# A change to a kernel

A Trainium2 kernel in Tile for eight cores. Each change is traced through the code before it is run; then its result is given, and at the end why.

## The inputs

From the reference program:

~~~python
D_MODEL = 1024
BATCH = 1
SEQ = 1024
DEPTH = 1
CHUNK = 64
Q_BLOCK = 128
PLE_DIM = 256
ROPE_THETA = 10000.0
DA_HEADS = 4
DA_QK_DIM = 64
DA_V_DIM = 128
DA_QK_W = DA_HEADS * 2 * DA_QK_DIM
DA_V_W = DA_HEADS * DA_V_DIM
ML_HEADS = 4
ML_DIM = 128
ML_W = ML_HEADS * ML_DIM
ML_CONV = 4
D_FF = 2816
FF_CONV = 3
EPS = 1e-6
IN_SIZES = (DA_QK_W, DA_QK_W, DA_V_W, 2 * ML_W, ML_W, ML_W, 2 * ML_HEADS, D_MODEL, D_MODEL)
N_IN = DA_QK_W * 2 + DA_V_W + 2 * ML_W + ML_W + ML_W + 2 * ML_HEADS + 2 * D_MODEL
kernel_name = "diffattn_mlstm_gated_hybrid_block"
_first_inputs = setup_float32
_narrow_inputs = setup_float32
~~~

The reference program's inputs, by name, type and shape, before any split over the cores:

~~~text
x: bfloat16 [1, 1024, 1024]
p: bfloat16 [1, 1, 1024, 256]
norm1_g: bfloat16 [1, 1024]
w_in: bfloat16 [1, 1024, 5640]
b_if: bfloat16 [1, 8]
conv_m_w: bfloat16 [1, 4, 1024]
lam_q1: bfloat16 [1, 64]
lam_k1: bfloat16 [1, 64]
lam_q2: bfloat16 [1, 64]
lam_k2: bfloat16 [1, 64]
da_norm_g: bfloat16 [1, 128]
ml_norm_g: bfloat16 [1, 128]
w_ya: bfloat16 [1, 512, 1024]
w_yb: bfloat16 [1, 512, 1024]
w_o: bfloat16 [1, 1024, 1024]
norm2_g: bfloat16 [1, 1024]
w_up: bfloat16 [1, 1024, 5632]
conv_f_w: bfloat16 [1, 3, 2816]
conv_f_b: bfloat16 [1, 2816]
w_down: bfloat16 [1, 2816, 1024]
w_ple: bfloat16 [1, 256, 1024]
w_pg: bfloat16 [1, 1024, 1024]
final_g: bfloat16 [1024]
~~~

## The kernel

This version passes the check below. Parts that the changes do not touch are left out, as marked.

~~~python
from concourse.libnrt import PhysicalAddress, get_dma_mask_from_physical, logical_to_physical_core_id
import math
import numpy as np
import ml_dtypes
from concourse import mybir
import concourse.bass as bass
ACT = mybir.ActivationFunctionType
OP = mybir.AluOpType
AX = mybir.AxisListType
BF = mybir.dt.bfloat16
F32 = mybir.dt.float32
RG = [list(range(8))]
ALL8 = ("core_a", "core_b", "hbm")
# ... lines 14 to 20 stand in the diff
    inv = 10000.0 ** (-np.arange(0, 64, 2, dtype=np.float64) / 64)
    ang = np.arange(1024)[None, :] * inv[np.arange(128) % 32][:, None]
    cs = np.concatenate([np.cos(ang), np.sin(ang)], axis=1).astype(np.float32)
    cb = np.zeros((8, 128, 274))
    for c in range(8):
        cb_ = cb[c]
        cb_[:, 273] = 1.0 if c else 0.0
        for p in range(128):
            if p % 64 < 32:
                cb_[p + 32, p] = -1.0
# ... lines 31 to 40 left out
    cf = np.concatenate([triu, np.eye(128)], axis=1).astype(np.float32)
    return cs, _bf(cb), cf
def kernel(tc, ins, outs):
    nc = tc.nc
    out = outs[0][0]
    V, S, T, G = nc.vector, nc.scalar, nc.tensor, nc.gpsimd
    SY = nc.sync
    pid = nc.partition_id()
    hid = pid % 4
    kind = pid // 4
    t_cs, t_cb, t_cf = _tables()
    I32 = mybir.dt.int32
    NE = 4
    def bc(ap, shape, axis):
        return ap.unsqueeze(axis).broadcast_to(shape)
    def exchange(dst, src, repeat=None, rearrange=None, stream=None, behind=None):
        kw = dict(stream=stream) if stream is not None else {}
        with tc.collective(replica_groups=RG, shared_outs=[dst], sems=1, **kw) as cc:
            (r,) = cc.sems
            a = dict(repeat=repeat) if repeat else dict(rearrange=rearrange)
            inc = cc.remote_dma_broadcast_einops(dst, src, remote_sem=r, **a)
            if behind:
                send = next(i for i in reversed(nc.cur_bb.bb.instructions) if "RemoteDMABroadcast" in type(i).__name__ or "Trigger" in type(i).__name__)
                with tc.issue_after(send):
                    behind()
            cc.wait_inc(r, inc, acquire=[dst])
    AG = "R p f -> S p R f"
    A2A = "R p S f -> S p R f"
    with (
        tc.tile_pool(name="cst", bufs=1) as cst,
        tc.tile_pool(name="pw", bufs=1) as pw,
    ):
        ms = tc.manual_schedule(engines={mybir.EngineType.SP})
        ms.__enter__()
        s1m = tc.tile_pool(name="s1", bufs=1)
        s1 = s1m.__enter__()
        pms = []
        def psum(name, bufs):
            m = tc.tile_pool(name=name, bufs=bufs, space=bass.MemoryType.PSUM)
            pms.append(m)
            return m.__enter__()
        w1 = s1.tile([128, 8, 128], BF, name="w1")
        w0 = s1.tile([128, 8, 136], BF, name="w0")
        w2 = s1.tile([128, 8, 128], BF, name="w2")
# ... lines 85 to 105 stand in the diff
        vrows = s1.tile([NV, 128], BF, name="vrows")
        SY.dma_start(out=vrows[0:66, :], in_=ins["conv_f_w"][0].rearrange("t (c p) -> (t c) p", p=128))
        SY.dma_start(out=vrows[66:88, :], in_=ins["conv_f_b"][0].rearrange("(c p) -> c p", p=128))
        SY.dma_start(out=vrows[88:96, :], in_=ins["norm2_g"][0].rearrange("(c p) -> c p", p=128))
        SY.dma_start(out=vrows[96:100, :], in_=ins["conv_m_w"][0][:, bass.ds(hid * 128, 128)])
        SY.dma_start(out=vrows[100:104, :], in_=ins["conv_m_w"][0][:, bass.ds(hid * 128 + 512, 128)])
# ... lines 112 to 186 stand in the diff
        SY.dma_start(out=wo[:], in_=ins["w_o"][0].rearrange("(k p) n -> p k n", p=128))
        w_up = ins["w_up"][0].rearrange("(k p) n -> p k n", p=128)
        wff = []
        def ffload(pool, g, tag, after=None):
            u = pool.tile([128, 2, 8, 256], BF, name=f"wu{g}", tag=f"wu{tag}")
            if after is not None:
                G.tensor_copy(u[0:1, 0, 0, 0:1], after[0:1, 0, 0:1])
            SY.dma_start(out=u[:, 0], in_=w_up[:, :, g * 256:(g + 1) * 256])
            SY.dma_start(out=u[:, 1], in_=w_up[:, :, 2816 + g * 256:2816 + (g + 1) * 256])
            d = pool.tile([128, 2, 1024], BF, name=f"wd{g}", tag=f"wd{tag}")
            SY.dma_start(out=d[:], in_=ins["w_down"][0][g * 256:(g + 1) * 256, :].rearrange("(k p) n -> p k n", p=128))
            wff.append((u, d))
        for g in range(NE):
# ... lines 200 to 220 stand in the diff
            p = pool.tile([128, 512], F32, name=name)
            for k in range(8):
                T.matmul(p[:], w[:, k, 0:128], all_tok(k, c), start=(k == 0), stop=(k == 7))
            return p
        oX = cst.tile([128, 8, 130], BF, name="oX")
        rX = cst.tile([128, 8, 130], BF, name="rX")
        gst = cst.tile([128, 8, 2, 130], BF, name="gst")
        rgt = cst.tile([128, 8, 2, 130], BF, name="rgt")
        rg = [rgt[:, :, n, :] for n in range(2)]
        V.memset(oX[:, 0, 0:2], 0.0)
# ... lines 231 to 245 stand in the diff
                    G.memset(t[o:o + 64, 0:1024], 0.0)
                    G.tensor_copy(t[o:o + 8, 0:1024].rearrange("p (b j i) -> p b j i", j=2, i=64)[:, :, 1 - c, :], mk[o:o + 8, c, :].unsqueeze(2).broadcast_to([8, 8, 64]))
# ... lines 248 to 279 stand in the diff
                V.tensor_tensor(lp[:, 0, :], lamt[:, 0, :], lamt[:, 1, :], OP.mult)
                V.tensor_tensor(lp[:, 1, :], lamt[:, 2, :], lamt[:, 3, :], OP.mult)
            ls = s1.tile([1, 2], F32, name="ls")
            V.tensor_reduce(ls[:], lp[:], AX.X, OP.add)
            le = s1.tile([1, 2], F32, name="le")
            S.activation(le[:], ls[:], ACT.Exp)
            nl = s1.tile([1, 1], F32, name="nl")
            V.tensor_tensor(nl[:], le[:, 1:2], le[:, 0:1], OP.subtract)
            V.tensor_scalar(nl[:], nl[:], -0.2, None, OP.add)
            pl = psm.tile([128, 512], F32, name="sm")
            T.matmul(pl[:, 0:1], onesf[0:1, :], nl[:], start=True, stop=True)
            nlam = s1.tile([128, 1], F32, name="nlam")
            V.tensor_copy(nlam[:], pl[:, 0:1])
            with tc.issue_after(lastr.ins):
                vectors(pwt, "wt")
                V.tensor_scalar(gda[:], vec[:, 104:105], 0.8 * RS, None, OP.mult)
            def da_tile(b, ls, n):
                ext = 128 * (b + 1)
                w = 512 if ext <= 512 else 1024
                ps = []
                nm = s1.tile([128, 2], F32, name="nm", bufs=3)
                Ps = [s1.tile([128, 1024], BF, name=f"P{m}", bufs=2) for m in range(2)]
                for m in range(2):
# ... lines 303 to 305 left out
                    for c0 in range(0, ext, 512):
                        c1 = min(ext, c0 + 512)
                        T.matmul(p[:, o + c0:o + c1], qT[m][:, b * 128:(b + 1) * 128], kT[m][:, c0:c1], start=True, stop=True)
                    ps.append(p[:, o:o + ext])
                    if w == 1024:
                        mx = s1.tile([128, 1], F32, name="mx", bufs=3)
                        V.tensor_reduce(mx[:], ps[m], AX.X, OP.max)
# ... lines 313 to 317 left out
                for m in range(2):
                    S.activation(Ps[m][:, 0:ext], ps[m], ACT.Exp, bias=nm[:, m:m + 1], scale=0.125, accum_out=ls[:, m, n:n + 1])
                return Ps
            def da_av(b, Ps, ls, n, pO):
# ... lines 322 to 326 left out
                V.tensor_scalar(dm[:], ident[:], r1[:], None, OP.mult)
                WT = s1.tile([128, 8, 128], BF, name="WT", bufs=2)
                for k0 in range(0, nk, 4):
                    w = min(4, nk - k0)
                    pt = pwt.tile([128, 4, 128], F32, name="wt")
                    for j in range(w):
                        kb = slice((k0 + j) * 128, (k0 + j + 1) * 128)
                        T.matmul(pt[:, j, :], Ps[0][:, kb], ident[:], start=True, stop=False)
                        T.matmul(pt[:, j, :], Ps[1][:, kb], dm[:], start=False, stop=True)
                    (V.tensor_copy if k0 else S.copy)(WT[:, k0:k0 + w, :], pt[:, 0:w, :])
                for kb in range(nk):
                    T.matmul(pO, WT[:, kb, :], vA[:, kb, :], start=(kb == 0), stop=(kb == nk - 1))
            def da_square(pO, ss, n):
                sq = s1.tile([128, 128], F32, name="sqda", bufs=2)
                S.activation(sq[:], pO, ACT.Square, scale=1.0 / math.sqrt(128.0), accum_out=ss[:, n:n + 1])
            def da_norm(bs, pO, ss, ls):
                e2 = s1.tile([128, 4], F32, name="e2", bufs=2)
                V.scalar_tensor_tensor(e2[:], ls[:, 0, :], EPS, ls[:, 0, :], OP.mult, OP.mult)
                V.tensor_tensor(ss[:], ss[:], e2[:], OP.add)
                rsqrt(e2[:], ss[:], 4)
                pa = pwt.tile([128, 8, 128], BF, name="wt")
                for h in range(2):
                    ao = s1.tile([128, 2, 128], BF, name="ao", bufs=2)
                    V.tensor_tensor(ao[:], pO[:, 256 * h:256 * h + 256].rearrange("p (n e) -> p n e", n=2), bc(e2[:, 2 * h:2 * h + 2], [128, 2, 128], 2), OP.mult)
                    for n in range(2):
                        T.transpose(pa[:, 2 * h + n, :], ao[:, n, :], ident[:])
                for h in range(2):
                    S.mul(oX[:, bs[h]:bs[h] + 2, 2:130], pa[:, 2 * h:2 * h + 2, :], gda[:])
            with tc.high_priority():
                order = (1, 0, 7, 6, 5, 4, 3, 2)
                prev = None
                for i in range(9):
# ... lines 359 to 362 left out
                        n = i % 4 // 2 * 2 + b % 2
                        cur = b, da_tile(b, ls, n), ls, n
                    if i:
                        c, Ps, lsp, n = prev
                        if i % 4 == 1:
                            pO = psm.tile([128, 512], F32, name="sm")
                            ss = s1.tile([128, 4], F32, name="ssda", bufs=2)
                        da_av(c, Ps, lsp, n, pO[:, n * 128:(n + 1) * 128])
                        da_square(pO[:, n * 128:(n + 1) * 128], ss, n)
                        if i % 4 == 0:
# ... lines 373 to 389 stand in the diff
                p = pmm.tile([128, 512], F32, name="mm")
                for t in range(n):
# ... lines 392 to 399 stand in the diff
                V.tensor_scalar(gmlh[:], vec[:, 105:106], 0.5, None, OP.mult)
                dg = s1.tile([128, 8, 128], BF, name="dg")
                for t in range(8):
                    V.tensor_scalar(dg[:, t, :], ident[:], vec[:, 96 + t:97 + t], None, OP.mult)
            a_sb = s1.tile([128, 8], F32, name="a_sb")
            Wt = s1.tile([128, 8, 128], BF, name="Wt")
            wkb = s1.tile([128, 8], F32, name="wkb")
            dec = s1.tile([128, 8], F32, name="dec")
            wie = s1.tile([128, 2, 8], F32, name="wie")
            gi = s1.tile([128, 8], F32, name="gi")
            gf = s1.tile([128, 8], F32, name="gf")
            with tc.high_priority():
                V.tensor_copy(gi[:], gl[:, :, bass.ds(hid, 1)].rearrange("p t o -> p (t o)"))
                V.tensor_copy(gf[:], gl[:, :, bass.ds(hid + 4, 1)].rearrange("p t o -> p (t o)"))
# ... lines 414 to 416 left out
                S.activation(ex[:], na[:], ACT.Exp)
                sp = s1.tile([128, 8], F32, name="sp")
                S.activation(sp[:], ex[:], ACT.Ln, bias=1.0)
                lf = s1.tile([128, 8], F32, name="lf")
                V.scalar_tensor_tensor(lf[:], gf[:], 0.0, sp[:], OP.min, OP.subtract)
                LP = s1.tile([128, 9], F32, name="LP")
                V.memset(LP[:, 0:1], 0.0)
                V.tensor_tensor_scan(LP[:, 1:9], onesf[:, 0:8], lf[:], 0.0, OP.mult, OP.add)
                pb = psm.tile([128, 512], F32, name="sm")
                T.matmul(pb[:, 0:8], triut, lf[:], start=True, stop=False)
                T.matmul(pb[:, 0:8], onesf[:], LP[:, 0:8], start=False, stop=True)
                V.tensor_tensor(a_sb[:], gi[:], pb[:, 0:8], OP.subtract)
                Bs = s1.tile([128, 8], F32, name="Bs")
                V.tensor_copy(Bs[:], pb[:, 0:8])
                pr = psm.tile([128, 512], F32, name="sm")
                T.matmul(pr[0:8, 0:128], a_sb[:], idf, start=True, stop=True)
                T.matmul(pr[0:8, 128:256], Bs[:], idf, start=True, stop=True)
# ... lines 434 to 437 left out
                pr = psm.tile([128, 512], F32, name="sm")
                T.matmul(pr[0:1, 0:8], m8[:, 127:128], idf[0:8, 0:8], start=True, stop=True)
                mc = s1.tile([1, 9], F32, name="mc")
                V.memset(mc[:, 0:1], 0.0)
                V.tensor_tensor_scan(mc[:, 1:9], onesf[0:1, 0:8], pr[0:1, 0:8], 0.0, OP.mult, OP.max)
                pr = psm.tile([128, 512], F32, name="sm")
                T.matmul(pr[0:8, 0:1], mc[:, 0:8], onesf[0:1, 0:1], start=True, stop=True)
                T.matmul(pr[:, 8:17], onesf[0:1, :], mc[:], start=True, stop=True)
# ... lines 446 to 449 left out
                V.tensor_tensor(dk[:, 0], mcb[:, 0:8], mcb[:, 1:9], OP.subtract)
                V.tensor_tensor(dk[:, 1], a_sb[:], mcb[:, 1:9], OP.subtract)
                S.activation(dec[:], dk[:, 0], ACT.Exp)
                S.activation(wkb[:], dk[:, 1], ACT.Exp)
# ... lines 454 to 456 left out
                V.tensor_tensor(mdi[:], bc(mo[:], [8, 8, 128], 1), bc(idf[0:8, 0:8], [8, 8, 128], 2), OP.mult)
                for c in range(2):
                    pM = psm.tile([128, 512], F32, name="sm")
                    T.matmul(pM[:], onesf[0:8, :], mdi[:, 4 * c:4 * c + 4].rearrange("o b i -> o (b i)"), start=True, stop=True)
                    wa = s1.tile([128, 4, 128], F32, name="wa", tag="P0", bufs=2)
                    V.tensor_tensor(wa[:], bc(a_sb[:, 4 * c:4 * c + 4], [128, 4, 128], 2), pM[:].rearrange("p (b i) -> p b i", b=4), OP.subtract)
                    G.tensor_tensor(wa[:], wa[:], bc(mmask, [128, 4, 128], 1), OP.add)
                    S.activation(Wt[:, 4 * c:4 * c + 4], wa[:], ACT.Exp)
                u = s1.tile([8, 2, 128], F32, name="u8")
                V.tensor_scalar(u[:, 0], mo[:], mcb[0:8, 9:10], -1.0, OP.subtract, OP.mult)
                V.scalar_tensor_tensor(u[:, 1], mo[:], -1.0, ab8[:, 128:256], OP.mult, OP.subtract)
                V.tensor_scalar(u[:, 1], u[:, 1], math.log(4.0 * math.sqrt(128.0)), 40.0, OP.add, OP.min)
                S.activation(u[:], u[:], ACT.Exp)
                pr = psm.tile([128, 512], F32, name="sm")
# ... lines 471 to 482 stand in the diff
                    for t in range(4):
                        T.matmul(p[:], dg[:, o + t, :], z[:, c * 512 + t:c * 512 + t + 512], start=(t == 0), stop=(t == 3))
# ... lines 485 to 498 stand in the diff
            with tc.high_priority():
                pKT = ptr.tile([128, 8, 128], BF, name="pt")
                for b in range(8):
                    T.transpose(pKT[:, b, :], kc[:, b * 128:(b + 1) * 128], ident[:])
                V.tensor_tensor(KW, pKT[:], bc(wkb[:], [128, 8, 128], 2), OP.mult)
                for c in range(2):
                    pS = scb()
                    for b in range(4):
                        o = (4 * c + b) * 128
                        T.matmul(pS[:, b * 128:(b + 1) * 128], kc[:, o:o + 128], qc[:, o:o + 128], start=True, stop=True)
                    V.tensor_tensor(SW[:, 4 * c:4 * c + 4], pS[:].rearrange("p (b i) -> p b i", b=4), Wt[:, 4 * c:4 * c + 4], OP.mult)
                prev = None
                for b0 in range(0, 7, 3):
                    pc = scb()
                    for b in range(b0, min(7, b0 + 3)):
                        o = (b - b0) * 129
                        T.matmul(pc[:, o:o + 129], KW[:, b, :], vA[:, b, 0:129], start=True, stop=True)
# ... lines 516 to 518 left out
                        else:
                            V.scalar_tensor_tensor(C[:], prev[:], dec[:, b:b + 1], pc[:, o:o + 129], OP.mult, OP.add)
                        S.copy(Cb[:, b + 1, 0:129], C[:])
                        prev = C
                for c in range(2):
                    bs = slice(4 * c, 4 * c + 4)
                    mv = s1.tile([128, 4, 2], F32, name="mv", bufs=2)
                    for b in range(4 * c, 4 * c + 4):
                        pi = scb()
                        T.matmul(pi[:, 0:129], SW[:, b, :], vA[:, b, 0:129], start=True, stop=True)
                        T.matmul(pi[:, 129:258], qc[:, b * 128:(b + 1) * 128], Cb[:, b, 0:129], start=True, stop=True)
                        et = s1.tile([128, 129], F32, name="et", bufs=2)
                        S.mul(et[:], pi[:, 129:258], wie[:, 0, b:b + 1])
                        V.tensor_tensor(hh[:, b, 0:129], et[:], pi[:, 0:129], OP.add)
# ... lines 533 to 538 left out
                    V.tensor_tensor(D[:], D[:], wie[:, 1, bs], OP.max)
                    D2 = s1.tile([128, 4], F32, name="D2", bufs=2)
                    V.scalar_tensor_tensor(D2[:], D[:], EPS, D[:], OP.mult, OP.mult)
                    V.tensor_tensor(D2[:], mv[:, :, 1], D2[:], OP.add)
                    V.tensor_scalar(D2[:], D2[:], 256.0, None, OP.mult)
                    rsqrt(D[:], D2[:], 4)
                    ph = ptr.tile([128, 8, 128], BF, name="pt")
                    for b in range(4):
                        hmn = s1.tile([128, 128], BF, name="hmn", bufs=2)
                        V.tensor_scalar(hmn[:], hh[:, 4 * c + b, 0:128], mv[:, b, 0:1], D[:, b:b + 1], OP.subtract, OP.mult)
# ... lines 549 to 564 stand in the diff
        exchange(rX[:], oX[:], rearrange=A2A, stream="m")
        exchange(rgt[:].rearrange("p r n f -> p r (n f)"), gst[:].rearrange("p s n f -> p s (n f)"), rearrange=A2A, stream="g")
        s1m.__exit__(None, None, None)
        with (
            tc.tile_pool(name="late", bufs=1, reuse_waits="tile") as late,
            tc.tile_pool(name="pb", bufs=6, space=bass.MemoryType.PSUM) as pb,
            tc.tile_pool(name="pd", bufs=2, space=bass.MemoryType.PSUM) as pd,
        ):
            NL = 9
# ... lines 574 to 576 left out
            SY.dma_start(out=wple[:], in_=ins["w_ple"][0].rearrange("(k p) n -> p k n", p=128))
            def bank():
                return pb.tile([128, 512], F32, name="b")
# ... lines 580 to 585 left out
            for h0 in (0, 4):
                bs = []
                for lo, hi in dsl:
                    b = bank()
                    for d in range(lo, hi):
                        for h in range(4):
                            T.matmul(b[:, (d - lo) * 130:(d - lo + 1) * 130], wy[:, h0 + h, d * 128:(d + 1) * 128], rX[:, h0 + h, :], start=(h == 0), stop=(h == 3))
                    bs.append(b)
                ys.append(bs)
            pT = cst.tile([128, 2, 128], BF, name="pT")
            ph = pd.tile([128, 1024], BF, name="d")
            for k in range(2):
                T.transpose(ph[:, k * 128:(k + 1) * 128], pp[:, k * 128:(k + 1) * 128], ident[:])
            S.copy(pT[:].rearrange("p k t -> p (k t)"), ph[:, 0:256])
            mg = late.tile([128, 8, 130], BF, name="mg")
            for i, (lo, hi) in enumerate(dsl):
# ... lines 602 to 604 left out
                V.scalar_tensor_tensor(m1[:, 0:n], rg[0][:, lo:hi, :], 1.0, w130(ys[0][i])[:, 0:n], OP.add, OP.mult)
                V.scalar_tensor_tensor(m2[:, 0:n], rg[1][:, lo:hi, :], 1.0, w130(ys[1][i])[:, 0:n], OP.add, OP.mult)
                V.tensor_tensor(mg[:, lo:hi, :], m1[:, 0:n], m2[:, 0:n], OP.add)
            wpg = pw.tile([128, 8, 1024], BF, name="wpg", tag="wy")
            SY.dma_start(out=wpg[:], in_=ins["w_pg"][0].rearrange("(k p) n -> p k n", p=128))
            ob = [dbank(), dbank(), bank()]
# ... lines 611 to 616 left out
            for i, (lo, hi) in enumerate(dsl):
                n = hi - lo
                V.scalar_tensor_tensor(x1[:, lo:hi, 0:130], w130(ob[i])[:, 0:n], 0.5, xT[:, lo:hi, 0:130], OP.mult, OP.add)
                V.tensor_tensor(x1b[:, lo:hi, 0:130], x1[:, lo:hi, 0:130], bc(vec[:, 88 + lo:88 + hi], [128, n, 130], 2), OP.mult)
                S.activation(sqs[:, lo:hi, :], x1[:, lo:hi, 0:130], ACT.Square, scale=1.0 / 32)
            pss = bank()
            for k in range(8):
                T.matmul(pss[:, 0:130], onesbb[:], sqs[:, k, :], start=(k == 0), stop=(k == 7))
            rsb = late.tile([128, 132], F32, name="rsb")
            se = late.tile([128, 130], F32, name="se")
            V.tensor_scalar(se[:], pss[:, 0:130], EPS, 256.0, OP.add, OP.mult)
            rsqrt(rsb[:, 0:130], se[:], 130)
# ... lines 629 to 631 left out
            V.tensor_copy(rs2[:], two(rsb[:]))
            dn = [dbank(), dbank()]
            def up(g):
                wu, wd = wff[g]
                pa = bank()
                pg_ = bank()
# ... lines 638 to 644 left out
                V.tensor_tensor(ab[:, :, 0:130], pa[:, 0:260].rearrange("p (t n) -> p t n", t=2), bc(rsb[:, 0:130], [128, 2, 130], 1), OP.mult)
                cv = late.tile([128, 2, 128], BF, name="cv", bufs=3)
                for t in range(2):
                    f = 2 * g + t
                    av = ab[:, t, :]
                    V.tensor_scalar(cv[:, t], av[:, 0:128], vec[:, f:f + 1], vec[:, 66 + f:67 + f], OP.mult, OP.add)
                    V.scalar_tensor_tensor(cv[:, t], av[:, 1:129], vec[:, 22 + f:23 + f], cv[:, t], OP.mult, OP.add)
                    V.scalar_tensor_tensor(cv[:, t], av[:, 2:130], vec[:, 44 + f:45 + f], cv[:, t], OP.mult, OP.add)
                ge = late.tile([128, 2, 128], BF, name="ge", bufs=3)
                S.activation(ge[:].rearrange("p t n -> p (t n)"), cv[:].rearrange("p t n -> p (t n)"), ACT.Gelu_apprx_tanh)
                gr = late.tile([128, 2, 128], F32, name="gr", bufs=3)
                V.tensor_tensor(gr[:], pg_[:, 0:256].rearrange("p (t n) -> p t n", t=2), bc(rs2[:], [128, 2, 128], 1), OP.mult)
                ff = late.tile([128, 2, 128], BF, name="ff", bufs=3)
                G.tensor_tensor(ff[:], ge[:], gr[:], OP.mult)
# ... lines 659 to 670 left out
            pl_ = [bank(), bank()]
# ... lines 672 to 675 left out
            for c in range(2):
                S.copy(pls[:, 4 * c:4 * c + 4].rearrange("p d t -> p (d t)"), pl_[c][:])
            for c in range(2):
                for n, (g, wd, ff) in enumerate(pend):
# ... lines 680 to 685 left out
            for o in (x2b, x2):
                for c in range(2):
                    dsl_ = slice(4 * c, 4 * c + 4)
                    V.tensor_tensor(o[:, dsl_], dn[c][:].rearrange("p (d i) -> p d i", d=4), x1v[:, dsl_], OP.add)
# ... lines 690 to 693 left out
            pgs = [bank() for _ in pieces]
            pg_d = [pgs[i][:, (d - lo) * 128:(d - lo + 1) * 128] for i, (lo, hi) in enumerate(pieces) for d in range(lo, hi)]
            first, final = [lo for lo, hi in pieces], [hi - 1 for lo, hi in pieces]
            for d0, k0 in ((0, 0), (0, 4), (4, 0), (4, 4)):
                for d in range(d0, d0 + 4):
                    for k in range(k0, k0 + 4):
                        T.matmul(pg_d[d], wpg[:, k, d * 128:(d + 1) * 128], x2b[:, k, :], start=(k == 0 and d in first), stop=(k == 7 and d in final))
            ptf = [pd.tile([128, 512], BF, name="d") for _ in range(2)]
            pss = bank()
            for i, (lo, hi) in enumerate(pieces):
                n = (hi - lo) * 128
                tp = late.tile([128, 2, 128], BF, name="tp", bufs=4)[:, 0:hi - lo]
                lasttp = S.activation(tp.rearrange("p d t -> p (d t)"), pgs[i][:, 0:n], ACT.Tanh, scale=0.5)
                u3 = late.tile([128, 2, 128], F32, name="u3", bufs=2)[:, 0:hi - lo]
                V.scalar_tensor_tensor(u3, tp, 1.0, pls[:, lo:hi], OP.add, OP.mult)
                V.scalar_tensor_tensor(x3[:, lo:hi], u3, 0.5, x2[:, lo:hi], OP.mult, OP.add)
                lastsq = S.activation(sq3[:, lo:hi], x3[:, lo:hi], ACT.Square, scale=1.0 / 32)
                for d in range(lo, hi):
                    T.matmul(pss[:, 0:1], sq3[:, d, :], onesbb[:, 0:1], start=(d == 0), stop=(d == 7))
            with tc.issue_after(lasttp.ins):
                for d in range(4):
                    S.mul(x3g[:, d], x3[:, d], vec[:, 106 + d:107 + d])
            V.tensor_tensor(x3g[:, 4:8], x3[:, 4:8], bc(vec[:, 110:114], [128, 4, 128], 2), OP.mult)
            for d in range(8):
                T.transpose(ptf[d // 4][:, (d % 4) * 128:(d % 4 + 1) * 128], x3g[:, d, :], ident[:])
            sf = late.tile([128, 1], F32, name="sf")
            V.tensor_scalar(sf[:], pss[:, 0:1], EPS, 256.0, OP.add, OP.mult)
# ... lines 721 to 731 left out
            with tc.collective(replica_groups=RG, shared_outs=[r6[:]], sems=4) as cc:
                for arm in tc.SwitchCoreId([mybir.EngineType.Pool], n=256):
# ... lines 734 to 736 left out
                    to = PhysicalAddress.from_phys(phys[0], node_id=node)
                    mask = get_dma_mask_from_physical(phys[lg % 8], phys[0])
                    for sem, sl in zip(cc.sems, cuts):
                        cc.remote_dma(r6[:, lg % 8, sl], ot[sl.start // 512][:, sl.start % 512:sl.start % 512 + 256], remote_sem=sem, pid=to.pnc, routing_id=to.rid, dma_engine_mask=mask)
                    if lg == lead:
                        total = sum(bin(get_dma_mask_from_physical(p, phys[0])).count("1") for p in phys)
                        for sem, sl in zip(cc.sems, cuts):
                            cc.wait_inc(sem, total, acquire=[r6[:, :, sl]])
# ... lines 745 to 750 left out
~~~

## The check

Each version is built for the chip and then run in the instruction-level simulator with its race detector on. The run must end, and the outputs must be finite and agree with the reference within bounds. A version can fail by a data race, a semaphore race, a deadlock, NaN or inf, wrong values, a read of memory that it has not written, or a refusal by the build. The simulator fills memory that was never written with NaN and refuses most reads of bytes that still belong to an earlier tile. Tile gives a tile its slot at its first write; tiles of one tag take their slots in the order in which the code first writes them, while other ready work may be reordered; a deadlock over slots is found when the kernel is built.

## Change 1, to the kernel above

~~~diff
--- before.py
+++ after.py
@@ -14,7 +14,7 @@
 EPS = 1e-6
 NEG = -1.0e30
 def input_shard_spec():
-    return {"x": (None, ("core_a", "core_b", "hbm"), None)}
+    return {}
 def _bf(a):
     return np.ascontiguousarray(a).astype(ml_dtypes.bfloat16)
 def _tables():
@@ -85,21 +85,51 @@
         w3 = s1.tile([128, 8, 128], BF, name="w3")
         cs = s1.tile([128, 2, 1024], F32, name="cs")
         W = {n: s1.tile([128, 8, 128], BF, name="w" + n) for n in ("ga", "gb")}
-        pmm = psum("pmm", 3)
-        ptr = psum("ptr", 2)
-        psm = psum("psm", 1)
         x = ins["x"][0]
-        xt = cst.tile([128, 1024], BF, name="xt")
-        SY.dma_start(out=xt[:], in_=x)
         ident = cst.tile([128, 128], BF, name="ident")
         SY.dma_start(out=ident[:], in_=nc.inline_tensor(_bf(np.eye(128)), name="c_id")[:])
-        g1b = s1.tile([128, 1024], BF, name="g1b")
-        SY.dma_start(out=g1b[:], in_=ins["norm1_g"][0].partition_broadcast(128))
+        grow = s1.tile([8, 128], BF, name="grow")
+        SY.dma_start(out=grow[:], in_=ins["norm1_g"][0].rearrange("(c p) -> c p", p=128))
+        xt = [s1.tile([128, 1028], BF, name=f"xt{b}") for b in range(8)]
+        def xload(b):
+            SY.dma_start(out=xt[b][:, 0:1024], in_=x[b * 128:(b + 1) * 128, :])
+        for b in range(4):
+            xload(b)
         w_in = ins["w_in"][0].rearrange("(k p) n -> p k n", p=128)
         def wload(t, c):
             SY.dma_start(out=t, in_=w_in[:, :, bass.ds(c, 128)])
         base = hid * 128 + kind * 1536
         wload(w1[:], base + 512)
+        for b in range(4, 8):
+            xload(b)
+        cb = cst.tile([128, 274], BF, name="cb")
+        rotm, mmask, mk, flag = cb[:, 0:128], cb[:, 128:256], cb[:, 256:272].rearrange("p (c b) -> p c b", c=2), cb[:, 272:274].bitcast(F32)
+        bif = s1.tile([128, 8], BF, name="bif")
+        lamt = s1.tile([1, 4, 64], BF, name="lamt")
+        cf = s1.tile([128, 256], F32, name="cf")
+        triut, idf = cf[:, 0:128], cf[:, 128:256]
+        cosk, sink = cs[:, 0, :], cs[:, 1, :]
+        onesf = cst.tile([128, 128], F32, name="onesf")
+        V.memset(onesf[:], 1.0)
+        onesbb = cst.tile([128, 128], BF, name="onesbb")
+        V.memset(onesbb[:], 1.0)
+        RS = 1.0 / 16
+        def rsqrt(y, x, n):
+            t = cst.tile([128, 132], F32, name="rsq_t", bufs=1) if n > 4 else cst.tile([128, 4], F32, name="rsq_s", bufs=4)
+            t = t[:, 0:n]
+            V.tensor_scalar(y.bitcast(I32), x.bitcast(I32), -0.5, 1597463007.0, OP.mult, OP.add)
+            for c in (-3.0, -12.0):
+                if n == 1:
+                    V.scalar_tensor_tensor(t, y, x, y, OP.mult, OP.mult)
+                else:
+                    V.tensor_tensor(t, y, x, OP.mult)
+                    V.tensor_tensor(t, t, y, OP.mult)
+                V.scalar_tensor_tensor(y, t, c, y, OP.add, OP.mult)
+        SY.dma_start(out=cb[:], in_=nc.inline_tensor(t_cb, name="c_cb")[bass.ds(pid, 1)].rearrange("o p f -> (o p) f"))
+        c_cs = nc.inline_tensor(t_cs, name="c_cs")[:].rearrange("p (a t) -> p a t", a=2)
+        SY.dma_start(out=cs[:, :, 0:512], in_=c_cs[:, :, 0:512])
+        wload(w2[:], base)
+        SY.dma_start(out=cs[:, :, 512:1024], in_=c_cs[:, :, 512:1024])
         wload(w0[:, :, 0:128], base + 1024)
         SY.dma_start(out=w0[:, :, 128:136], in_=w_in[:, :, 3584:3592])
         NV = 114
@@ -112,75 +142,20 @@
         SY.dma_start(out=vrows[104:105, :], in_=ins["da_norm_g"][:, :])
         SY.dma_start(out=vrows[105:106, :], in_=ins["ml_norm_g"][:, :])
         SY.dma_start(out=vrows[106:114, :], in_=ins["final_g"].rearrange("(c p) -> c p", p=128))
-        cb = cst.tile([128, 274], BF, name="cb")
-        rotm, mmask, mk, flag = cb[:, 0:128], cb[:, 128:256], cb[:, 256:272].rearrange("p (c b) -> p c b", c=2), cb[:, 272:274].bitcast(F32)
-        bif = s1.tile([128, 8], BF, name="bif")
-        lamt = s1.tile([1, 4, 64], BF, name="lamt")
-        cf = s1.tile([128, 256], F32, name="cf")
-        triut, idf = cf[:, 0:128], cf[:, 128:256]
-        cosk, sink = cs[:, 0, :], cs[:, 1, :]
-        onesf = cst.tile([128, 128], F32, name="onesf")
-        V.memset(onesf[:], 1.0)
-        onesbb = cst.tile([128, 128], BF, name="onesbb")
-        V.memset(onesbb[:], 1.0)
-        RS = 1.0 / 16
-        cm05 = cst.tile([128, 1], F32, name="cm05")
-        G.memset(cm05[:], -0.5)
-        def rsqrt(y, x, n):
-            t = cst.tile([128, 132], F32, name="rsq_t", bufs=1) if n > 4 else cst.tile([128, 4], F32, name="rsq_s", bufs=4)
-            t = t[:, 0:n]
-            V.tensor_scalar(y.bitcast(I32), x.bitcast(I32), -0.5, 1597463007.0, OP.mult, OP.add)
-            for c in (-3.0, -12.0):
-                if n == 1:
-                    V.scalar_tensor_tensor(t, y, x, y, OP.mult, OP.mult)
-                else:
-                    V.tensor_tensor(t, y, x, OP.mult)
-                    V.tensor_tensor(t, t, y, OP.mult)
-                V.scalar_tensor_tensor(y, t, c, y, OP.add, OP.mult)
-        junk = s1.tile([128, 1024], BF, name="junk", tag="P0", bufs=2)
-        ss = s1.tile([128, 1], F32, name="ss1")
-        S.activation(ss[:], onesf[:, 0:1], ACT.Square)
-        sb = s1.tile([128, 1], F32, name="sb1")
-        S.activation(junk[:, 0:512], xt[:, 0:512], ACT.Square, scale=1.0 / 32, accum_out=ss[:])
-        V.tensor_tensor_reduce(out=junk[:, 512:1024], in0=xt[:, 512:1024], in1=xt[:, 512:1024], scale=1.0 / 1024, scalar=EPS, op0=OP.mult, op1=OP.add, accum_out=sb[:])
-        hm = s1.tile([128, 1040], BF, name="hm")
-        ptx = psm.tile([128, 512], F32, name="sm")
-        for k in range(8):
-            T.matmul(ptx[:, 2 * k:2 * k + 2], xt[:, k * 128:(k + 1) * 128], ident[:, 126:128], start=True, stop=True)
-        V.tensor_tensor(ss[:], ss[:], sb[:], OP.add)
-        rs1 = s1.tile([128, 1], F32, name="rs1")
-        G.tensor_tensor(rs1[:], ss[:], cm05[:], OP.pow)
-        hs = s1.tile([128, 1024], BF, name="hs", tag="Wc", bufs=2)
-        pt = ptr.tile([128, 8, 128], BF, name="pt")
-        hf = s1.tile([128, 256], F32, name="hf", tag="P1", bufs=2)
-        S.mul(hf[:], xt[:, 768:1024], rs1[:])
-        G.tensor_tensor(hs[:, 768:1024], hf[:], g1b[:, 768:1024], OP.mult)
-        for sl in (slice(0, 384), slice(384, 768)):
-            V.scalar_tensor_tensor(hs[:, sl], xt[:, sl], rs1[:], g1b[:, sl], OP.mult, OP.mult)
-        pt2 = ptr.tile([128, 8, 128], BF, name="pt")
-        for k in range(8):
-            lastt = T.transpose((pt, pt2)[k // 4][:, k % 4, :], hs[:, k * 128:(k + 1) * 128], ident[:])
-        V.tensor_copy(hm[:, 0:512], pt[:, 0:4, :].rearrange("p k t -> p (k t)"))
-        lasth = S.copy(hm[:, 512:1024], pt2[:, 0:4, :].rearrange("p k t -> p (k t)"))
-        S.copy(hm[:, 1024:1040], ptx[:, 0:16])
-        hTx = s1.tile([128, 8, 1040], BF, name="hT")
-        hT = hTx[:, :, 0:1024].rearrange("p r (k t) -> p r k t", t=128)
-        exchange(hTx[:], hm[:], repeat=AG)
-        V.tensor_copy(w2[0:1, 0, 0:2], hm[0:1, 511:513])
-        wload(w2[:], base)
         SY.dma_start(out=bif[:], in_=ins["b_if"][0].partition_broadcast(128))
-        SY.dma_start(out=cb[:], in_=nc.inline_tensor(t_cb, name="c_cb")[bass.ds(pid, 1)].rearrange("o p f -> (o p) f"))
-        SY.dma_start(out=cs[:].rearrange("p a b -> p (a b)"), in_=nc.inline_tensor(t_cs, name="c_cs")[:])
         SY.dma_start(out=cf[:], in_=nc.inline_tensor(t_cf, name="c_cf")[:])
         for n, k in enumerate(("lam_q1", "lam_k1", "lam_q2", "lam_k2")):
             SY.dma_start(out=lamt[:, n, :], in_=ins[k][:, :])
         wload(w3[:], hid * 128 + 3072)
+        xo = s1.tile([128, 1024], BF, name="xo")
+        SY.dma_start(out=xo[:], in_=x[bass.ds(pid * 128, 128), :])
+        xh = s1.tile([2, 1024], BF, name="xh")
+        SY.dma_start(out=xh[:], in_=x[bass.ds((pid * 128 + 1022) % 1024, 2), :])
         wload(W["ga"][:], pid * 128 + 3592)
         wload(W["gb"][:], pid * 128 + 4616)
         pp = cst.tile([128, 256], BF, name="pp")
         SY.dma_start(out=pp[:], in_=ins["p"][0, 0][bass.ds(pid * 128, 128), :])
         wy = pw.tile([128, 8, 1024], BF, name="wy")
-        G.tensor_copy(wy[0:1, 0, 0:1], hTx[0:1, 0, 0:1])
         SY.dma_start(out=wy[:, 0:4, :], in_=ins["w_ya"][0].rearrange("(k p) n -> p k n", p=128))
         SY.dma_start(out=wy[:, 4:8, :], in_=ins["w_yb"][0].rearrange("(k p) n -> p k n", p=128))
         wo = pw.tile([128, 8, 1024], BF, name="wo")
@@ -200,21 +175,61 @@
             ffload(pw, g, g)
         vec = cst.tile([128, NV], F32, name="vec")
         xT = cst.tile([128, 8, 132], BF, name="xT")
-        pt = pmm.tile([128, 8, 128], BF, name="mm")
-        with tc.issue_after(lastt.ins):
-            for k in range(8):
-                T.transpose(pt[:, k, :], xt[:, k * 128:(k + 1) * 128], ident[:])
-        with tc.issue_after(lasth.ins):
-            S.copy(xT[:, :, 2:130], pt[:])
-        def warm(pool):
-            p = pool.tile([128, 512], F32, name="mm")
-            for _ in range(13):
-                T.matmul(p[:], hm[:, 0:128], hm[:, 0:512], start=True, stop=True)
+        hT = s1.tile([128, 8, 8, 128], BF, name="hT")
+        gv = s1.tile([128, 8], F32, name="gv")
+        ss8 = s1.tile([128, 8], F32, name="ss8")
+        rs8 = s1.tile([128, 8], F32, name="rs8")
+        rsS = s1.tile([128, 1024], F32, name="rsS")
+        def gfold(w):
+            for k in range(4):
+                S.mul(w[:, k, :], w[:, k, :], gv[:, k:k + 1])
+            gfold_pool(w, 4)
+        def gfold_pool(w, k0):
+            n = w.shape[2]
+            G.tensor_tensor(w[:, k0:8, :], w[:, k0:8, :], bc(gv[:, k0:8], [128, 8 - k0, n], 2), OP.mult)
+        def transposes(pool, name):
+            S.activation(ss8[:, 0:1], onesf[:, 0:1], ACT.Square)
+            pv = pool.tile([128, 1024], BF, name=name)
+            T.transpose(pv[:, 0:8], grow[:], ident[0:8, 0:8])
+            V.tensor_copy(gv[:], pv[:, 0:8])
+            for b in range(8):
+                junk = s1.tile([128, 1024], BF, name="junk", tag="P0" if b in (1, 4) else "P1", bufs=2)
+                if b in (1, 4):
+                    V.tensor_tensor_reduce(out=junk[:], in0=xt[b][:, 0:1024], in1=xt[b][:, 0:1024], scale=1.0 / 1024, scalar=0.0, op0=OP.mult, op1=OP.add, accum_out=ss8[:, b:b + 1])
+                else:
+                    S.activation(junk[:], xt[b][:, 0:1024], ACT.Square, scale=1.0 / 32, accum_out=ss8[:, b:b + 1])
+                pt = pool.tile([128, 1024], BF, name=name)
+                for k in range(8):
+                    T.transpose(pt[:, k * 128:(k + 1) * 128], xt[b][:, k * 128:(k + 1) * 128], ident[:])
+                V.tensor_copy(hT[:, b].rearrange("p k t -> p (k t)"), pt[:])
+                if b == 3:
+                    V.tensor_tensor(w1[:], w1[:], bc(gv[:], [128, 8, 128], 2), OP.mult)
+        def rstd(bank):
+            V.tensor_scalar(ss8[:], ss8[:], EPS, 256.0, OP.add, OP.mult)
+            rsqrt(rs8[:], ss8[:], 8)
+            rh = s1.tile([128, 2, 8], BF, name="rh")
+            V.tensor_copy(rh[:, 0], rs8[:])
+            V.tensor_tensor(rh[:, 1], rs8[:], rh[:, 0], OP.subtract)
+            rsb = [bank(), bank()]
+            for b in range(8):
+                for i in range(2):
+                    T.matmul(rsb[b // 4][:, (b % 4) * 128:(b % 4 + 1) * 128], rh[:, i, b:b + 1].broadcast_to([128, 128]), ident[:], start=(i == 0), stop=(i == 1))
+            for c in range(2):
+                S.copy(rsS[:, c * 512:(c + 1) * 512], rsb[c][:])
+            return rsb
         def vectors(pool, name):
             pv = pool.tile([128, 1024], BF, name=name)
             T.transpose(pv[:, 0:NV], vrows[:], ident[0:NV, 0:NV])
             V.tensor_copy(vec[:], pv[:, 0:NV])
-            V.tensor_scalar(xT[:, :, 0:2], hTx[:, bass.ds((pid + 7) % 8, 1), 1024:1040].rearrange("p o (k t) -> p (o k) t", t=2), flag, None, OP.mult)
+        def own(pool, name):
+            pt = pool.tile([128, 1024], BF, name=name)
+            for k in range(8):
+                T.transpose(pt[:, k * 128:(k + 1) * 128], xo[:, k * 128:(k + 1) * 128], ident[:])
+            S.copy(xT[:, :, 2:130], pt[:].rearrange("p (k t) -> p k t", k=8))
+            pt = pool.tile([128, 1024], BF, name=name)
+            for k in range(8):
+                T.transpose(pt[:, 2 * k:2 * k + 2], xh[:, k * 128:(k + 1) * 128], ident[0:2, 0:2])
+            V.tensor_scalar(xT[:, :, 0:2], pt[:, 0:16].rearrange("p (k t) -> p k t", t=2), flag, None, OP.mult)
         def all_tok(k, c):
             return hT[:, 4 * c:4 * c + 4, k, :]
         def proj(pool, name, w, c):
@@ -231,15 +246,18 @@
         V.memset(gst[:, 0, :, 0:2], 0.0)
         def merge_gates(pmm, lastx):
             for n, w in enumerate((W["ga"], W["gb"])):
+                gfold_pool(w, 0)
                 for c in range(2):
                     p = proj(pmm, "mm", w, c)
-                    S.activation(gst[:, 4 * c:4 * c + 4, n, 2:130], p[:].rearrange("p (b t) -> p b t", t=128), ACT.Tanh, scale=0.5)
+                    gp = s1.tile([128, 512], BF, name="gp", bufs=2)
+                    V.tensor_tensor(gp[:], p[:], rsS[:, c * 512:(c + 1) * 512], OP.mult)
+                    S.activation(gst[:, 4 * c:4 * c + 4, n, 2:130], gp[:].rearrange("p (b t) -> p b t", t=128), ACT.Tanh, scale=0.5)
             with tc.issue_after(lastx.ins):
                 V.tensor_copy(gst[:, 1:8, :, 0:2], gst[:, 0:7, :, 128:130])
         def attention(psc, pwt, pmm, psm):
-            warm(pmm)
-            kT = [s1.tile([128, 1028], BF, name=f"kT{m}", tag=f"A{m}") for m in range(2)]
-            qT = [s1.tile([128, 1028], BF, name=f"qT{m}", tag=f"B{m}") for m in range(2)]
+            transposes(pwt, "wt")
+            kT = xt[0:2]
+            qT = xt[2:4]
             for m in range(2):
                 o = 64 - 64 * m
                 for t, c in ((kT[m], 0), (qT[m], 1)):
@@ -248,32 +266,43 @@
             def rope(ps, dst, c):
                 sl = slice(c * 512, (c + 1) * 512)
                 zb = s1.tile([128, 512], BF, name="zb", bufs=2)
-                S.copy(zb[:], ps[:, 0:512])
+                S.copy(zb[:], ps)
                 pr = psm.tile([128, 512], F32, name="sm")
                 T.matmul(pr[:], rotm, zb[:], start=True, stop=True)
                 t1 = s1.tile([128, 512], F32, name="t1", tag="P0", bufs=2)
                 t2 = s1.tile([128, 512], F32, name="t2", tag="P1", bufs=2)
-                V.tensor_tensor(t1[:], ps[:, 0:512], cosk[:, sl], OP.mult)
+                V.tensor_tensor(t1[:], ps, cosk[:, sl], OP.mult)
                 last = V.tensor_tensor(t2[:], pr[:], sink[:, sl], OP.mult)
                 for m in range(2):
                     h = slice(64 * m, 64 * m + 64)
                     (V if m else G).tensor_tensor(dst[m][h, sl], t1[h, :], t2[h, :], OP.add)
                 return last
-            def projq(w, c):
+            def projq(w):
                 p = psc.tile([128, 1024], F32, name="sc")
-                for k in range(8):
-                    T.matmul(p[:, 0:512], w[:, k, 0:128], all_tok(k, c), start=(k == 0), stop=(k == 7))
+                for c in range(2):
+                    for k in range(8):
+                        T.matmul(p[:, c * 512:(c + 1) * 512], w[:, k, 0:128], all_tok(k, c), start=(k == 0), stop=(k == 7))
                 return p
+            kp = projq(w1)
+            rsb = rstd(lambda: pwt.tile([128, 512], F32, name="wt"))
+            gfold(w2)
+            gfold(w0)
+            qp = projq(w2)
             for c in range(2):
-                rope(projq(w1, c), kT, c)
-                lastr = rope(projq(w2, c), qT, c)
-            vA = s1.tile([128, 8, 128], BF, name="vD", tag="SW")
+                sl = slice(c * 512, (c + 1) * 512)
+                for j in range(2):
+                    V.tensor_tensor(cs[:, j, sl], cs[:, j, sl], rsb[c][:], OP.mult)
+                rope(kp[:, sl], kT, c)
+            for c in range(2):
+                lastr = rope(qp[:, c * 512:(c + 1) * 512], qT, c)
+            vA = xt[4][:, 0:1024].rearrange("p (b t) -> p b t", b=8)
             for h in range(2):
                 p = pmm.tile([128, 512], F32, name="mm")
                 for t in range(4):
                     for k in range(8):
                         T.matmul(p[:, t * 128:(t + 1) * 128], hT[:, 4 * h + t, k, :], w0[:, k, 0:128], start=(k == 0), stop=(k == 7))
-                S.copy(vA[:, 4 * h:4 * h + 4, :], p[:].rearrange("p (t e) -> p t e", t=4))
+                for t in range(4):
+                    S.mul(vA[:, 4 * h + t, :], p[:, t * 128:(t + 1) * 128], rs8[:, 4 * h + t:4 * h + t + 1])
             gda = s1.tile([128, 1], F32, name="gda")
             lp = s1.tile([1, 2, 64], F32, name="lp")
             with tc.issue_after(lastr.ins):
@@ -373,17 +402,24 @@
                             da_norm((order[i - 3], order[i - 1]), pO, ss, lsp)
                     prev = cur
                 lastx = V.tensor_copy(oX[:, 1:8, 0:2], oX[:, 0:7, 128:130])
+            own(pwt, "wt")
             merge_gates(pmm, lastx)
         def mlstm(psc, ptr, pmm, psm):
             def scb():
                 return psc.tile([128, 512], F32, name="sc")
-            warm(pmm)
-            zk = s1.tile([128, 1028], BF, name="zk", tag="A0")
-            zq = s1.tile([128, 1028], BF, name="zq", tag="A1")
+            transposes(ptr, "pt")
+            zk = xt[0]
+            zq = xt[1]
             V.memset(zk[:, 0:3], 0.0)
             V.memset(zq[:, 0:3], 0.0)
             vA = s1.tile([128, 8, 130], BF, name="vA")
             V.memset(vA[:, :, 128:130], 1.0)
+            pk = [proj(pmm, "mm", w1, c) for c in range(2)]
+            rstd(scb)
+            gfold(w0)
+            gfold(w2)
+            for c in range(2):
+                V.tensor_tensor(zk[:, 3 + c * 512:515 + c * 512], pk[c][:], rsS[:, c * 512:(c + 1) * 512], OP.mult)
             gl = s1.tile([128, 8, 8], F32, name="gl")
             for t0 in range(0, 8, 3):
                 n = min(8, t0 + 3) - t0
@@ -392,8 +428,10 @@
                     for k in range(8):
                         T.matmul(p[:, t * 136:(t + 1) * 136], hT[:, t0 + t, k, :], w0[:, k, :], start=(k == 0), stop=(k == 7))
                 pv = p[:, 0:n * 136].rearrange("p (t e) -> p t e", e=136)
-                S.copy(vA[:, t0:t0 + n, 0:128], pv[:, :, 0:128])
-                lastg = V.tensor_tensor(gl[:, t0:t0 + n, :], pv[:, :, 128:136], bc(bif[:], [128, n, 8], 1), OP.add)
+                V.tensor_tensor(gl[:, t0:t0 + n, :], pv[:, :, 128:136], bc(rs8[:, t0:t0 + n], [128, n, 8], 2), OP.mult)
+                lastg = V.tensor_tensor(gl[:, t0:t0 + n, :], gl[:, t0:t0 + n, :], bc(bif[:], [128, n, 8], 1), OP.add)
+                for t in range(n):
+                    S.mul(vA[:, t0 + t, 0:128], pv[:, t, 0:128], rs8[:, t0 + t:t0 + t + 1])
             with tc.issue_after(lastg.ins):
                 vectors(ptr, "pt")
                 gmlh = s1.tile([128, 1], F32, name="gmlh")
@@ -471,12 +509,11 @@
                 for q in range(2):
                     T.matmul(pr[:, 8 * q:8 * q + 8], u[:, q, :], idf[0:8, 0:8], start=True, stop=True)
                 V.tensor_copy(wie[:].rearrange("p a b -> p (a b)"), pr[:, 0:16])
-            kc = s1.tile([128, 1024], BF, name="kc", tag="g1b")
-            qc = s1.tile([128, 1028], BF, name="qc", tag="B0")
-            for z, w in ((zk, w1), (zq, w2)):
-                for c in range(2):
-                    p = proj(pmm, "mm", w, c)
-                    S.copy(z[:, 3 + c * 512:515 + c * 512], p[:])
+            for c in range(2):
+                p = proj(pmm, "mm", w2, c)
+                V.tensor_tensor(zq[:, 3 + c * 512:515 + c * 512], p[:], rsS[:, c * 512:(c + 1) * 512], OP.mult)
+            kc = xt[7]
+            qc = xt[2]
             for z, y, o in ((zk, kc, 4), (zq, qc, 0)):
                 for c in range(2):
                     p = pmm.tile([128, 512], F32, name="mm")
@@ -485,14 +522,17 @@
                     tk = s1.tile([128, 512], BF, name="tk", bufs=2)
                     S.activation(tk[:], p[:], ACT.Tanh, scale=0.5)
                     V.scalar_tensor_tensor(y[:, c * 512:(c + 1) * 512], tk[:], 1.0, p[:], OP.add, OP.mult)
-            so = s1.tile([128, 1028], BF, name="so", tag="B1")[:, 0:1024].rearrange("p (b t) -> p b t", t=128)
+            so = xt[3][:, 0:1024].rearrange("p (b t) -> p b t", t=128)
+            gfold_pool(w3, 0)
             for c in range(2):
                 p = proj(pmm, "mm", w3, c)
+                gp = s1.tile([128, 512], BF, name="gp", bufs=2)
+                V.tensor_tensor(gp[:], p[:], rsS[:, c * 512:(c + 1) * 512], OP.mult)
                 to = s1.tile([128, 512], BF, name="tk", bufs=2)
-                S.activation(to[:], p[:], ACT.Tanh, scale=0.5)
+                S.activation(to[:], gp[:], ACT.Tanh, scale=0.5)
                 V.tensor_scalar(so[:, 4 * c:4 * c + 4].rearrange("p b i -> p (b i)"), to[:], 1.0, gmlh[:], OP.add, OP.mult)
-            KW = s1.tile([128, 1024], BF, name="KW", tag="Wc", bufs=2).rearrange("p (b t) -> p b t", t=128)
-            SW = s1.tile([128, 8, 128], BF, name="SW", tag="SW")
+            KW = xt[5][:, 0:1024].rearrange("p (b t) -> p b t", b=8)
+            SW = xt[4][:, 0:1024].rearrange("p (b t) -> p b t", b=8)
             hh = s1.tile([128, 8, 132], F32, name="hh")
             Cb = s1.tile([128, 8, 130], BF, name="Cb")
             V.memset(Cb[:, 0, :], 0.0)
@@ -549,16 +589,14 @@
                         T.transpose(ph[:, b, :], hmn[:], ident[:])
                     V.tensor_tensor(oX[:, bs, 2:130], ph[:, 0:4, :], so[:, bs], OP.mult)
                 lastx = V.tensor_copy(oX[:, 1:8, 0:2], oX[:, 0:7, 128:130])
+            own(ptr, "pt")
             merge_gates(pmm, lastx)
-        for m in reversed(pms):
-            m.__exit__(None, None, None)
-        pms.clear()
         E = mybir.EngineType
         for arm in tc.Switch({e: kind for e in (E.PE, E.Activation, E.DVE, E.Pool)}, 2):
             if arm == 0:
                 attention(psum("psc", 2), psum("pwt", 2), psum("pmm", 1), psum("psm", 1))
             else:
-                mlstm(psum("qsc", 3), psum("qtr", 1), psum("qmm", 2), psum("qsm", 1))
+                mlstm(psum("qsc", 3), psum("qtr", 2), psum("qmm", 2), psum("qsm", 1))
             for m in reversed(pms):
                 m.__exit__(None, None, None)
             pms.clear()
~~~

### Trace

1. Hunks in diff order.
 - The shard spec becomes `{}`, so `x` is whole.
 - The setup hunk drops the outer pools `pmm/ptr/psm`, the cst `xt`, and `g1b`. It adds `grow`, eight `xt[b]` of [128,1028] BF, and a split `cs` load.
 - The next hunk drops the local norm, `hm` and the all-gather `exchange(hTx, hm)`, and adds `xo`, `xh`.
 - The helpers hunk adds `hT`, `gv`, `ss8`, `rs8`, `rsS`, `gfold`, `transposes`, `rstd`, `own`.
 - The gates hunk adds `gp` and scaling by `rsS`.
 - The attention hunk aliases `kT`, `qT`, `vA` onto `xt` and scales `cs`.
 - The mLSTM hunks alias `zk`, `zq`, `kc`, `qc`, `so`, `KW`, `SW` onto `xt` and reorder projections.
 - `own(...)` runs before `merge_gates`, and `qtr` goes from 1 to 2.

2. Does any core lack a token? `xload(b)` reads rows `b*128:(b+1)*128`: b=0 gives 0..127, b=4 gives 512..639, b=7 gives 896..1023. Before, each core held 128 rows and gathered. With an empty spec `x` has 1024 rows, so all indices are in bounds. `xo` takes `pid*128`, and `xh` takes `(pid*128+1022)%1024`: core 0 gives 1022..1023, core 3 gives 382..383, core 7 gives 894..895. Those equal the old halo, the last two tokens of rank `(pid+7)%8`; `flag` zeroes core 0.

3. Does a wait vanish with the removed exchange that something else needed? `hTx` is gone altogether, and the `w2` and `wy` copies existed only to delay loads. The later exchanges write `rX` and `rgt`, which are dedicated cst tiles with no earlier local contents, and each declares `shared_outs` and its own semaphore. Their acquire lines are unchanged and nothing shown relied on the first exchange.

4. PSUM: the outer pools and their exits go together. Attention holds psc 2 × [128,1024] F32 = 4 banks, pwt 2, pmm 1, psm 1: 8. The mLSTM arm holds 3+2+2+1 = 8. A [128,1024] BF tile is 2048 bytes, one bank. Full, but it fits the 8 banks.

5. `transposes`, by hand. `T.transpose(pv[:, 0:8], grow[:], ident[0:8, 0:8])` gives `gv[p,c]=g[c*128+p]`, matching `w_in` as "(k p) n -> p k n". At b=0 the PE fills `pt` with eight 128-column blocks and V copies them to `hT[:,0]`; at b=3 `w1` is folded as well; at b=7 the last block lands. Output runs are even and word-aligned, the form for which the Trainium skill's PSUM page says 2-byte transposes land at their own addresses. With two slots, block b+2 needs only the copy of block b, so no cycle.

6. Is every column of `ss8` written? Columns 1 and 4 come from `tensor_tensor_reduce` (scale 1/1024), the other six from `Square` with scale 1/32, both giving the mean square. The first dummy activation writes column 0 and the b=0 accumulation overwrites it, in the pattern the old `ss` had. The junk tags P0/P1 hold 2048 bytes × 2, the same size as `t1`, `t2` and `P{m}`; each junk has no later reader, so slots free at once.

7. `rstd`: x becomes 256(ms+eps). After the constant -3 the value is -2 times a Newton step; after -12 it is 16 times the next. Thus 16/sqrt(256(ms+eps)) is the right reciprocal root. `rsqrt(...,8)` takes `rsq_t[:,0:8]`. The matmul with stationary `rh[:, i, b:b+1].broadcast_to([128,128])` and moving `ident` gives out[m,n]=rh[n], the token's factor on every partition, with the high and low bf16 parts summed.

8. Do the eight groups sharing two banks lose sums? For b=0 start, stop complete before b=1's start; b=3 ends bank 0; b=4..7 use bank 1. A start clears bits but not data, as the PSUM page states, and each earlier group is already complete. Closed by the inner loop `for i in range(2)`.

9. Are the factors applied once each? In attention `cs[:, j, sl]` is multiplied by `rsb[c]` before `rope(kp[:, sl], ...)`, for c=0 then 1; both q ropes follow, using the same scaled `cs`. Both terms of the rope use `cs`, so k and q get one factor each. `vA` gets `rs8[:, 4*h+t]`, tokens being on partitions there. Gates use `rsS`, with features on partitions. In mLSTM `zk` and `zq` use `rsS`; `vA` and `gl` use `rs8`, bias after scaling; `w3` goes through `gp`. Folding with `gv` happens once per weight: `w1` in `transposes`, `w0` and `w2` by `gfold`, `w3`, `ga`, `gb` by `gfold_pool(w,0)`.

10. Aliases on `xt`. Attention: `kT` 0–1, `qT` 2–3, `vA` 4, all distinct. mLSTM: `zk` 0, `zq` 1, `qc` 2, `so` 3, `SW` 4, `KW` 5, `kc` 7, again distinct. Can the Pool memset of `kT` overtake the PE transposes? They are the same tile objects, so the write-after-read dependency is tracked. Columns 1024..1027 never come from the load: `z` is written at 0:3 and 3:1027, and the widest conv read is 512+3+512 = 1027. No unwritten byte is read.

11. Slot order in mLSTM: `pk` holds both `pmm` slots until `rsS` exists. `rstd` uses `scb`, a different pool, and needs only `transposes`, so the `zk` multiplies free `pmm` before the `gl` projection. In attention `rsb` holds both `wt` slots while `kp` and `qp` hold both `sc` slots; rope's `pr` uses `sm`. The cs multiplies free `wt` before `vectors`. No cycle.

12. Operands: `gfold_pool` on Pool has only SBUF inputs. Every V instruction has one PSUM input at most (`rsS` is the SBUF copy; cs is SBUF with `rsb` PSUM). `xh` transposes use [2,128] with `ident[0:2,0:2]`, two outputs each at word boundaries. DMAs do not cast.

13. Space: removed are cst xt 2048, g1b 2048, hm 2080, Wc 4096, A0/A1/B0/B1 8224, SW 2048, and 256 of hT, about 20.8 KB. Added are xt 16448, xo 2048, xh 2048, rsS 4096, gp 2048, grow 256 and small ones, about 27 KB. Net growth is about 6 KB. Left-out lines prevent an exact total; the printed tiles and rough sizes for the rest come to some 205–210 KB of about 212,800 bytes, so space stays an open risk, not a finding.

14. `own`: S writes `xT[:, :, 2:130]`, V writes `xT[:, :, 0:2]`; readers come after the switch. `vec` is still written by `vectors`, whose removed xT line moved here.

15. Forecast: no printed line yields a certain fault. The riskiest new access is the overwrite of `xt` as `kT`, `zk` and the others while transposes still read it, closed by the reuse of the same tile object. The remaining doubt is SBUF space, met at build. A pass is the likelier result.

Verdict before the run: it passes the check (chance of passing: 75 in 100).

### Result

The version passed the check.

## Why change 1 passed

A near version deadlocked:

~~~text
concourse.bass_interp.DeadlockException: Deadlock detected!
Tile kT0_330 (needed by I-334, InstMemset from kernel.py::266) is waiting for a slot of tag 'A0' of pool 's1' (bufs=1); all of that tag's slots are held by xt0_123.
Tile qT0_332 (needed by I-336, InstMemset from kernel.py::266) is waiting for a slot of tag 'B0' of pool 's1' (bufs=1); all of that tag's slots are held by xt2_125.
Tile kT1_331 (needed by I-338, InstMemset from kernel.py::266) is waiting for a slot of tag 'A1' of pool 's1' (bufs=1); all of that tag's slots are held by xt1_124.
[cut]
~~~

From that version to this one (the hunks that bear on the fault; 3 others are left out):

~~~diff
--- before.py
+++ after.py
@@ -259,6 +257,6 @@
         def attention(psc, pwt, pmm, psm):
             transposes(pwt, "wt")
-            kT = [s1.tile([128, 1028], BF, name=f"kT{m}", tag=f"A{m}") for m in range(2)]
-            qT = [s1.tile([128, 1028], BF, name=f"qT{m}", tag=f"B{m}") for m in range(2)]
+            kT = xt[0:2]
+            qT = xt[2:4]
             for m in range(2):
                 o = 64 - 64 * m
@@ -411,6 +409,6 @@
                 return psc.tile([128, 512], F32, name="sc")
             transposes(ptr, "pt")
-            zk = s1.tile([128, 1028], BF, name="zk", tag="A0")
-            zq = s1.tile([128, 1028], BF, name="zq", tag="A1")
+            zk = xt[0]
+            zq = xt[1]
             V.memset(zk[:, 0:3], 0.0)
             V.memset(zq[:, 0:3], 0.0)
@@ -515,6 +513,6 @@
                 p = proj(pmm, "mm", w2, c)
                 V.tensor_tensor(zq[:, 3 + c * 512:515 + c * 512], p[:], rsS[:, c * 512:(c + 1) * 512], OP.mult)
-            kc = s1.tile([128, 1024], BF, name="kc", tag="kc")
-            qc = s1.tile([128, 1028], BF, name="qc", tag="B0")
+            kc = xt[7]
+            qc = xt[2]
             for z, y, o in ((zk, kc, 4), (zq, qc, 0)):
                 for c in range(2):
@@ -525,5 +523,5 @@
                     S.activation(tk[:], p[:], ACT.Tanh, scale=0.5)
                     V.scalar_tensor_tensor(y[:, c * 512:(c + 1) * 512], tk[:], 1.0, p[:], OP.add, OP.mult)
-            so = s1.tile([128, 1028], BF, name="so", tag="B1")[:, 0:1024].rearrange("p (b t) -> p b t", t=128)
+            so = xt[3][:, 0:1024].rearrange("p (b t) -> p b t", t=128)
             gfold_pool(w3, 0)
             for c in range(2):
~~~

The easiest place to break is the reuse of the eight token buffers. `transposes` reads `xt[b]`; later the same bytes must hold `kT`, `qT`, `vA` in one arm and `zk`, `zq`, `qc`, `so`, `SW`, `KW`, `kc` in the other. The lines `kT = xt[0:2]`, `qT = xt[2:4]`, `zk = xt[0]` make these the same tiles, so no second slot is requested and the overwrite becomes an ordinary write after read, which Tile orders against the transposes and square sums.

The near version asked for new tiles under the tags of the old ones. Its message shows the effect: `kT0_330` waits for a slot of tag 'A0' (bufs=1), "held by xt0_123"; `qT0_332` waits on 'B0', held by `xt2_125`; `kT1_331` on 'A1', held by `xt1_124`. The waiting instruction is the memset `G.memset(t[o:o + 64, 0:1024], 0.0)`.

The rule, from the message, is that a bufs=1 tag gives its slot to a new tile only once the old one is released. Why `xt` was not released the message does not say. Likely, because `transposes` reads it in both Switch arms, its release falls after the Switch, while the waiting memset is inside an arm.

The distinct indices per arm keep the aliases from overlapping, and the 1028 columns leave room for the three leading columns of `zk` and `zq`.

On a chip. No chip run of this version is shown, and a pass in the simulator leaves that open.

The trace in hindsight. Step 10 decided it: aliases as the same tile objects, distinct indices per arm. It did not consider release across the Switch arms. The pass settles step 13's open SBUF space for this build.

Step 3 holds. `cc.wait_inc` makes this core's later accesses to the buffers in `acquire=` wait, and for the removed exchange that buffer was `hTx`. Its readers, the old `hT` view, the `xT` halo and the `wy` copy, went with it or now use local data, so no remaining line loses a wait that it needed.

Step 13's two sums stand: the removed items 2048+2048+2080+4096+8224+2048+256 give 20800 bytes, and the added items that it names give 26944, with `gv`, `ss8`, `rs8` and `rh` as the small ones. Its overall total rested on left-out lines.

Step 11's slot order was checked for PSUM only, not for the s1 tags where the near version stuck.

To carry over. When a buffer loaded before a Switch is reused inside its arms, check whether the reuse asks for a new tile under a single-slot tag or writes the same tile object; the former can deadlock at build.
